# A change to a kernel

A Trainium2 kernel in raw Bass. Each change is traced through the code before it is run; then its result is given, and at the end why.

## The inputs

From the reference program:

~~~python
D_MODEL = 1024
BATCH = 1
SEQ = 256
DEPTH = 2
CHUNK = 64
Q_BLOCK = 128
NORM_EPS = 1e-6
NEG_INF = -1e30
N_EVEN = (DEPTH + 1) // 2
N_ODD = DEPTH // 2
RWKV_HEAD_DIM = 64
RWKV_WIDTH = D_MODEL // 2
RWKV_HEADS = RWKV_WIDTH // RWKV_HEAD_DIM
DECAY_LORA = 64
ICLR_LORA = 64
GATE_LORA = 160
RWKV_GN_EPS = 1e-5 * RWKV_HEAD_DIM
RWKV_SPLITS = (RWKV_WIDTH, 2 * RWKV_WIDTH, 3 * RWKV_WIDTH,
               3 * RWKV_WIDTH + DECAY_LORA, 3 * RWKV_WIDTH + DECAY_LORA + ICLR_LORA)
RWKV_COLS = 3 * RWKV_WIDTH + DECAY_LORA + ICLR_LORA + GATE_LORA
S5_WIDTH = D_MODEL - RWKV_WIDTH
S5_GROUP = 16
S5_GROUPS = S5_WIDTH // S5_GROUP
S5_STATE = 64
S5_DT_MIN = 1e-3
S5_DT_MAX = 1e-1
IN_COLS = RWKV_COLS + S5_WIDTH
MIX_WIDTH = RWKV_WIDTH + S5_WIDTH
DIFF_HEAD_DIM = 64
DIFF_V_DIM = 2 * DIFF_HEAD_DIM
DIFF_HEADS = D_MODEL // DIFF_V_DIM
DIFF_WIDTH = DIFF_HEADS * DIFF_V_DIM
MEM_LEN = 256
MEM_HEADS = 4
MEM_HEAD_DIM = D_MODEL // MEM_HEADS
D_FF = 2816
N_EXPERTS = 8
TOP_K = 2
def setup_inputs(seed=0):
    out = dict(first_inputs(seed))
    for name, value in second_inputs(seed + 1).items():
        if name != "x":
            out[name + "_2"] = value
    return out
def setup_inputs(seed=0):
    import zlib
    import numpy as np
    out = dict(_drawn_inputs(seed))
    spreads = {}
    factors = {'norm_xattn': 4.273,
     'norm_mem': 4.042,
     'xa_q_gain': 4.222,
     'xa_k_gain': 3.902,
     'rw_k_k': 8.0,
     's5_lam_re': 64.0,
     's5_b_glu': 2.932,
     'da_lam_q1': 4.105,
     'norm1_g_2': 5.443,
     'q_norm_g_2': 48.912,
     'k_norm_g_2': 44.296,
     'sg_norm_g_2': 64.0,
     'norm2_g_2': 21.605,
     'moe_b_router': 4.763,
     'sg_b_2': 8.0}
    for name, (base, spread) in spreads.items():
        noise = np.random.default_rng([zlib.crc32(name.encode()), seed]).standard_normal(out[name].shape)
        drawn = base * np.exp(spread * noise) if base else spread * noise
        out[name] = jnp.asarray(drawn.astype(out[name].dtype))
    for name, factor in factors.items():
        out[name] = (out[name] * factor).astype(out[name].dtype)
    return out
~~~

## The kernel

This version passes the check below. Parts that the changes do not touch are left out, as marked.

~~~python
import math
from contextlib import ExitStack
import numpy as np
import concourse.bass as bass
from concourse import mybir
F32 = mybir.dt.float32
F32R = mybir.dt.float32r
I32 = mybir.dt.int32
ALU = mybir.AluOpType
ACT = mybir.ActivationFunctionType
AX = mybir.AxisListType.X
D, S, M, P = 1024, 256, 256, 128
KT = D // P
CH = 256
# ... lines 15 to 20 left out
FF, FFE, NE = 2816, 3584, 8
RING, HALVES = 3, 4
# ... lines 23 to 91 left out
LAYER_W = sum(LAYER_WIDTHS.values())
def offsets(widths):
    at, out = 0, {}
# ... lines 95 to 136 left out
FF_STEPS = FF // CH
# ... lines 138 to 164 left out
class Place:
# ... lines 166 to 178 left out
    def value(self, k, offset=0, scale=1):
        v = (self.n[k] + offset) * scale
        for turn, per, _ in self.loops:
            if per.get(k):
                v = turn * (per[k] * scale) + v
        return v
    def add(self, k, by=1):
        self.n[k] += by
    def step(self, what):
        self.labels.append(what)
        self.add("meet")
        return self.value("meet", scale=3)
def build(nc, small, const, x_t, mem_t, w, out_t):
    ctx = ExitStack()
    with ctx:
# ... lines 194 to 197 left out
        ring = sb("ring", [P, RING, KT * 288])
# ... lines 199 to 212 left out
        def over(name, at, shape, dtype=F32):
# ... lines 214 to 227 left out
        ps = ctx.enter_context(nc.psum_tensor("ps", [P, 8, 512], F32))
        def sm(name, a=0, b=None):
            at, width = SMALL_AT[name]
            return small_sb[:, at + a:at + (width if b is None else b)]
        def lay(l, name, a=0, b=None):
            at, width = LAYER_AT[name]
            at += LAYERS_AT + l * LAYER_W
            return small_sb[:, at + a:at + (width if b is None else b)]
        def cst(name, a=0, b=None):
            at, width = CONST_AT[name]
            return const_sb[:, at + a:at + (width if b is None else b)]
        def slot(i, n=1):
            return arena[:, i:i + n, :].rearrange("p a b -> p (a b)")
        def tiles(ap, n=S):
            return ap.rearrange("p (t n) -> p t n", n=n)
        def flat(t):
            return t[:, :, :].rearrange("p a b -> p (a b)")
        def banks(b, n=1):
            return ps[:, b:b + n, :].rearrange("p a b -> p (a b)")
        def scalars(ap, shape):
            return ap.unsqueeze(2).to_broadcast(shape)
        def repeated(ap, shape):
            return ap.unsqueeze(1).to_broadcast(shape)
        mem_sb = tiles(slot(0, 2))
        aq, ak = tiles(slot(4, 2)), tiles(slot(6, 2))
        av = slot(8, 2).rearrange("p (b n) -> p b n", b=2)
        ae = tiles(slot(10, 2))
        apt = slot(12, 2).rearrange("p (k u n) -> p k u n", k=2, n=P)
        apt4 = slot(12).rearrange("p (k u n) -> p k u n", k=2, n=P)
        bias = tiles(slot(14, 2))
        mem_sq, k_sq, q_sq = tiles(slot(4, 2)), tiles(slot(0, 2)), tiles(slot(14, 2))
        def act_buf(f):
            return tiles(slot(4)[:, (f % 2) * 512:(f % 2) * 512 + 512])
        def silu_buf(f):
            return tiles(slot(5)[:, (f % 2) * 512:(f % 2) * 512 + 512])
        def gate_conv(f):
            return tiles(slot(6)[:, (f % 2) * 512:(f % 2) * 512 + 512])
        def up_conv(f):
            return tiles(slot(7)[:, (f % 2) * 512:(f % 2) * 512 + 512])
        q_root, shift = tiny[:, 32:40], tiny[:, 40:48]
        x_tok = rstd[:, :].rearrange("p (b n) -> p b n", b=2)
        rank_col = route[:, 0:2 * SLOTS].rearrange("p (b s) -> p b s", b=2)
        gate_col = route[:, 32:32 + 2 * SLOTS].rearrange("p (b s) -> p b s", b=2)
        gate_row = route[:, 64:67]
        def raw_piece(n):
            r = n % RAWS
            return ring[:, r, 0:2048] if r < RING else more_raw[:, :]
        def split_piece(n):
            b = n % SPLITS
            if b < 2:
                return [t[:, 2 * b:2 * b + 2, :].rearrange("p a n -> p (a n)") for t in (w_hi, w_lo)]
            return [t[:, b - 2, :] for t in (more_hi, more_lo)]
        def by64(ap):
            return ap.rearrange("p (j n) -> p j n", n=C)
        z12, zg = tiles(slot(0, 3)), tiles(slot(3)[:, 0:3 * S])
        shift_tmp = tiles(slot(4, 3))
        R_, K_, V_, G_, A_, LW_, CL_, KK_ = (slot(i) for i in range(8))
        ar = slot(8, 2).rearrange("p (j n) -> p j n", n=2 * C)
        BE_, KA_, T_, TT_, LT_, MT_, NT_, WT_ = (slot(i) for i in range(10, 18))
        beta, kappa, tri, tri_t = by64(BE_), by64(KA_), by64(T_), by64(TT_)
        neg_lt, m_t, neg_nt, w_t = by64(LT_), by64(MT_), by64(NT_), by64(WT_)
        alpha_tok, beta_tok, kappa_tok, v_tok = by64(K_), by64(BE_), by64(KA_), by64(rstd[:, 0:1024])
        xbuf, uv, tat, ubuf = by64(A_), by64(LW_), by64(CL_), by64(KK_)
        o_t = mix[:, 0:RT, :]
        work = rstd[:, 0:1024]
        state = by64(rstd[:, 1024:1024 + RT * C])
        chunk_decay = tiny[:, 48:64]
        u_t = mix[:, RT:2 * RT, :]
        e_re, e_im = tiles(slot(0, 4)), tiles(slot(4, 4))
        s5b = [tiles(slot(8 + i)) for i in range(8)]
        c_re, c_im = tiles(slot(16)[:, 0:512], 32), tiles(slot(16)[:, 512:1024], 32)
        def s5t(i):
            return tiny[:, 64 + 16 * i:80 + 16 * i]
        x2_hi = over("x2_hi", 0, [P, KT, S], F32R)
        x2_lo = over("x2_lo", 8192, [P, KT, S], F32R)
        qk = tiles(slot(4, 2)[:, 0:5 * S])
        v_tok2 = tiles(slot(5)[:, 256:512], P)
        sv_tok = tiles(slot(5)[:, 512:1024])
        q_r = tiles(slot(6, 2)[:, 0:6 * S])
# ... lines 307 to 313 stand in the diff
        head_root = tiles(rstd[:, S:6 * S])
        sv_root = tiny[:, 6:8]
        q_top, q_shift, q_total = ([tiny[:, 64 + 24 * qb + 8 * i:72 + 24 * qb + 8 * i] for qb in range(2)]
                                   for i in range(3))
        loaded = sem("loaded")
        mem_loaded = sem("mem_loaded")
        arrived = [sem(f"arrived{i}") for i in range(RING)]
        hi_ready = sem("hi_ready")
        lo_ready = sem("lo_ready")
        half_used = sem("half_used")
        chunk_used = sem("chunk_used")
        evacuated = sem("evacuated")
        met = sem("met")
        silu_done = sem("silu_done")
        conv_done = sem("conv_done")
        act_ready = sem("act_ready")
        result_ready = sem("result_ready")
        down_done = sem("down_done")
        squared = sem("squared")
        summed = sem("summed")
        rooted = sem("rooted")
        normed = sem("normed")
        x_high = sem("x_high")
        x_low = sem("x_low")
        mem_squared = sem("mem_squared")
        mem_summed = sem("mem_summed")
        mem_rooted = sem("mem_rooted")
        mem_normed = sem("mem_normed")
        mem_high = sem("mem_high")
        mem_low = sem("mem_low")
        k_squared = sem("k_squared")
        k_summed = sem("k_summed")
        k_rooted = sem("k_rooted")
        k_scaled = sem("k_scaled")
        q_squared = sem("q_squared")
        q_summed = sem("q_summed")
        q_rooted = sem("q_rooted")
        scored = sem("scored")
        shifted = sem("shifted")
        raised = sem("raised")
        probable = sem("probable")
        p_turned = sem("p_turned")
        p_copied = sem("p_copied")
        attended = sem("attended")
        o_high = sem("o_high")
        o_low = sem("o_low")
        heads_squared = sem("heads_squared")
        heads_summed = sem("heads_summed")
        heads_rooted = sem("heads_rooted")
        heads_scaled = sem("heads_scaled")
        heads_turned = sem("heads_turned")
        heads_rotated = sem("heads_rotated")
        pair_scored = sem("pair_scored")
        pair_shifted = sem("pair_shifted")
        pair_raised = sem("pair_raised")
        pair_summed = sem("pair_summed")
        pair_probable = sem("pair_probable")
        pair_turned = sem("pair_turned")
        pair_copied = sem("pair_copied")
        block_attended = sem("block_attended")
        sv_squared = sem("sv_squared")
        sv_normed = sem("sv_normed")
        gating_done = sem("gating_done")
        x2_done = sem("x2_done")
        x2_high = sem("x2_high")
        x2_low = sem("x2_low")
        arena_free = sem("arena_free")
        slots_known = sem("slots_known")
        piece_arrived = [sem(f"piece_arrived{i}") for i in range(RAWS)]
        piece_hi = sem("piece_hi")
        piece_lo = sem("piece_lo")
        piece_used = sem("piece_used")
        gate_silu = sem("gate_silu")
        prod_done = sem("prod_done")
        turned = sem("turned")
        turned_hi = sem("turned_hi")
        turned_lo = sem("turned_lo")
        y_high = sem("y_high")
        y_out = sem("y_out")
        sel_built = sem("sel_built")
        side_done = sem("side_done")
        side_high = sem("side_high")
# ... lines 396 to 401 stand in the diff
            for turn, per, _ in at.loops:
                assert per.get(key, 0) % RING == 0
                if per.get(key):
                    value = turn * (16 * per[key] // RING) + value
            return n % RING, arrived[n % RING], value
        def half_slot(at, half):
            for _, per, _ in at.loops:
                assert per.get("half", 0) % 2 == 0
            return (2 * at.n["half"] + half) % HALVES
        def stream(sp, at, src, width=CH, rows=KT):
# ... lines 412 to 418 stand in the diff
        def stream_columns(sp, at, src, first, last):
            for c in range(first, last, CH):
                stream(sp, at, src[:, c:c + CH])
        def stream_memory(sp, at, l):
            stream_columns(sp, at, w["xa_w_kv"][l], 0, D)
            stream_columns(sp, at, w["xa_w_q"][l], 0, D)
            stream_columns(sp, at, w["xa_w_kv"][l], D, 2 * D)
            stream_columns(sp, at, w["xa_w_o"][l], 0, D)
        def stream_ff(sp, at, gate, up, down):
            for f in range(FF_STEPS):
                stream(sp, at, gate[:, f * CH:(f + 1) * CH])
                stream(sp, at, up[:, f * CH:(f + 1) * CH])
                if f:
                    stream(sp, at, down[(f - 1) * CH:f * CH, :], D, 2)
            stream(sp, at, down[(FF_STEPS - 1) * CH:FF_STEPS * CH, :], D, 2)
        def stream_moe(sp, at):
            moe = w["moe"].rearrange("(e c p) n -> e c p n", c=6 * PER_SLOT, p=P)
            known = None
            def piece(n, g, part):
                e, f = divmod(g, PER_SLOT)
                r = n % RAWS
                if n >= RAWS:
                    sp.wait_ge(piece_lo, n - RAWS + 1)
                if n == RING:
                    sp.wait_ge(arena_free, 1)
                c = 6 * f + part
                src = moe[e, c, :, :] if e < NE else moe[bass.ds(known[e - NE], 1), c, :, :].rearrange(
                    "e p n -> (e p) n")
                sp.dma_start(raw_piece(n), src).then_inc(piece_arrived[r], 16)
            sp.wait_ge(chunk_used, at.n["chunk"])
            for g in range(TURNS):
                if g == NE * PER_SLOT:
                    sp.wait_ge(slots_known, 1)
                    known = [sp.value_load(extra_expert[0:1, i:i + 1], min_val=0, max_val=NE - 1)
                             for i in range(EXTRA)]
                for part in range(4):
                    piece(first_piece(g) + part, g, part)
                if g:
                    for part in range(2):
                        piece(down_piece(g - 1) + part, g - 1, 4 + part)
            for part in range(2):
                piece(down_piece(TURNS - 1) + part, TURNS - 1, 4 + part)
            sp.wait_ge(piece_lo, PIECES)
        def sync_program(sp):
            at = Place()
            sp.dma_start(const_sb[:, :], const).then_inc(loaded, 16)
            sp.dma_start(small_sb[:, :], small).then_inc(loaded, 16)
            sp.dma_start(h[:, :, :], x_t.rearrange("(k p) n -> p k n", p=P)).then_inc(loaded, 16)
            hy = w["hy_w_in"][0]
            stream_columns(sp, at, hy, 0, 3 * RW)
            stream(sp, at, hy[:, 3 * RW:3 * RW + 288], 288)
            stream_columns(sp, at, hy, 3 * RW + 288, 4 * RW + 288)
            stream(sp, at, w["s5_w_glu"][0], RW, 4)
            stream_columns(sp, at, w["hy_w_out"][0], 0, D)
            stream_memory(sp, at, 0)
            stream_ff(sp, at, w["ff_w_gate"][0], w["ff_w_up"][0], w["ff_w_down"][0])
            stream_columns(sp, at, w["da_w_qkv"][0], 0, 3 * D)
            stream_columns(sp, at, w["da_w_o"][0], 0, D)
            stream_memory(sp, at, 1)
            stream_moe(sp, at)
            assert at.n["chunk"] == SECOND, (at.n["chunk"], SECOND)
            for l in range(2):
                for c in (2, 0, 1, 6, 7, 4, 5, 3):
                    stream_columns(sp, at, w["w_in_2"][l], c * CH, (c + 1) * CH)
                stream_columns(sp, at, w["w_out_2"][l], 0, D)
                up = w["ffn_w_up_2"][l]
                stream_ff(sp, at, up[:, 0:FF], up[:, FF:2 * FF], w["ffn_w_down_2"][l])
            sp.wait_ge(result_ready, 1)
            sp.dma_start(out_t.rearrange("(k p) n -> p k n", p=P), h[:, :, :]).then_inc(stored, 16)
            sp.wait_ge(stored, 16)
        mm = nc.tensor.matmul
        def next_chunk(pe, at, k_tiles=KT, width=CH):
            s_, arr, value = chunk_place(at)
            pe.wait_ge(arr, value)
            return ring[:, s_, 0:k_tiles * width].rearrange("p (k n) -> p k n", n=width)
        def used(last, at):
            last.then_inc(chunk_used, 1)
            at.add("chunk")
        def next_half(pe, at, half, width=CH):
            pe.wait_ge(lo_ready, at.value("half", scale=2) + (half + 1))
# ... lines 499 to 510 left out
        def pe_chunk(pe, at, bank, token=False, x=(x_hi, x_lo), ready=None):
# ... lines 512 to 528 left out
        def pe_project(pe, at, n, token=False, ready=None):
            for c in range(n):
                if c >= 4:
                    pe.wait_ge(evacuated, at.value("evac", -3))
# ... lines 533 to 566 left out
        def pe_head_norm(pe, at, sq=mix, table="heads", groups=1, per=1):
# ... lines 568 to 579 left out
        def pe_ff(pe, at):
# ... lines 581 to 595 left out
            def down(f):
                pe.wait_ge(act_ready, at.value("act", 1))
                for half in range(2):
                    ws = next_half(pe, at, half, D)
                    for o in range(KT):
                        cs = slice(o * P, (o + 1) * P)
                        ends = f == FF_STEPS - 1 and half == 1 and o % 2 == 1
# ... lines 603 to 610 left out
            for f in range(1, FF_STEPS):
                gate_up(f)
                down(f - 1)
            down(FF_STEPS - 1)
            at.add("evac", 4)
        def pe_softmax(pe, at, units, unit=lambda u: u):
# ... lines 617 to 633 left out
        def pe_memory(pe, at, l):
# ... lines 635 to 643 left out
            for c in range(4):
                pe.wait_ge(evacuated, at.value("evac", -3))
# ... lines 646 to 649 left out
            for c in range(4):
                pe.wait_ge(evacuated, at.value("evac", -3))
# ... lines 652 to 659 left out
            def scores(hd):
                pe.wait_ge(evacuated, at.value("evac", hd - 3))
# ... lines 662 to 670 left out
            pe.wait_ge(evacuated, at.value("evac"))
# ... lines 672 to 680 left out
            for c in range(4):
                pe.wait_ge(evacuated, at.value("evac", -3))
# ... lines 683 to 692 left out
            pe.wait_ge(evacuated, at.value("evac"))
# ... lines 694 to 896 left out
        def pe_second_mixer(pe, at, l):
            normed_before = 4 * (at.n["norm"] - 1)
            out = {}
            def bank_evacuated(ago):
                pe.wait_ge(evacuated, at.value("evac", 1 - ago))
# ... lines 902 to 968 left out
            def out_half(c, half, ready=None):
                n = 2 * at.n["half"] + 2 * out["ahead"] + half
                pe.wait_ge(lo_ready, n + 1)
# ... lines 972 to 981 left out
                last.then_inc(chunk_used if half else half_used, 1)
# ... lines 983 to 1010 left out
            def free_first(pair):
                if pair == 1:
                    pe.wait_ge(x2_done, 2 * l + 2)
# ... lines 1014 to 1041 left out
        def pe_moe(pe, at):
# ... lines 1043 to 1163 left out
            pe.wait_ge(met, at.step("the experts' sum"))
# ... lines 1165 to 1187 left out
        def copy(o, i, **kw):
            return nc.scalar.activation(o, i, ACT.Copy, **kw)
        def evac_one(eng, at, c, copy_out):
            eng.wait_ge(chunk_used, at.value("chunk", 1))
            copy_out(c, banks(c % 4)).then_inc(evacuated, 1)
# ... lines 1193 to 1204 left out
        def split_hi_half(act, at, half):
            s_, arr, value = chunk_place(at, "fetch")
            if half == 0:
                act.wait_ge(arr, value)
                at.split_chunks.append(at.n["fetch"])
                if at.n["half"] >= 2:
                    act.wait_ge(half_used, at.value("half", -1))
            elif at.n["half"] >= 2:
                act.wait_ge(chunk_used, at.split_chunks[-3] + 1)
# ... lines 1214 to 1221 left out
        def split_lo_half(dve, at, half):
            s_ = at.n["fetch"] % RING
            i = half_slot(at, half)
            dve.wait_ge(hi_ready, at.value("half", scale=2) + (half + 1))
            nc.vector.tensor_tensor(w_lo[:, i, :], ring[:, s_, half * 1024:half * 1024 + 1024], w_hi[:, i, :],
                                    ALU.subtract).then_inc(lo_ready, 1)
# ... lines 1228 to 1233 left out
        def act_project(act, at, n, copy_out=None, ahead=0):
# ... lines 1235 to 1246 left out
        def dve_project(dve, at, n, copy_out=None, ahead=0):
# ... lines 1248 to 1263 left out
        def act_norm(act, at, after=None, ahead=True, split=True):
            n, done = at.n["norm"], at.n["evac"] - 4
            def square(c):
                if after:
                    act.wait_ge(evacuated, done + c + 1)
# ... lines 1269 to 1293 left out
        def act_head_norm(act, at, dim, groups, more=None, into_x=False):
# ... lines 1295 to 1309 left out
        def act_softmax(act, at, scale, units):
# ... lines 1311 to 1322 left out
            copy(slot(12, 2)[:, 0:n], banks(4, 4)[:, 0:n])
            act.drain().then_inc(met, 1)
            act.wait_ge(met, at.step("transposes copied out"))
        def act_memory(act, at, l, ahead):
            n = 4 * l
            def evac(c, into):
                act.wait_ge(chunk_used, at.value("chunk", 1))
                into(c, tiles(ps[:, c, :])).then_inc(evacuated, 1)
                at.add("chunk")
                at.add("evac")
# ... lines 1333 to 1404 left out
        def act_ff(act, at, convolved=False):
            def silu(f):
                if convolved:
                    act.wait_ge(conv_done, at.value("conv", 1))
                    src = gate_conv(f)
                else:
                    act.wait_ge(chunk_used, at.value("chunk", 1))
                    src = tiles(ps[:, 2 * (f % 2), :])
                if f > 1:
                    act.wait_ge(act_ready, at.value("act", -1))
# ... lines 1415 to 1418 left out
            for f in range(1, FF_STEPS):
# ... lines 1420 to 1426 left out
            silu(FF_STEPS - 1)
# ... lines 1428 to 1561 left out
            act.wait_ge(met, at.step("exponentials for lambda"))
            for _ in range(4):
                act_softmax(act, at, 1.0, 4)
                act.drain().then_inc(met, 1)
                act.wait_ge(met, at.step("products with v"))
                act.drain().then_inc(met, 1)
                act.wait_ge(met, at.step("attention output"))
            act_head_norm(act, at, P, 8, into_x=True)
        def act_second_mixer(act, at, l):
            def evac(bank, into):
                act.wait_ge(chunk_used, at.value("chunk", 1))
                into(tiles(ps[:, bank, :])).then_inc(evacuated, 1)
                at.add("chunk")
                at.add("evac")
            def k_v(b):
                activate(head_sq[:, 4, :], b[:, 0, :], ACT.Square).then_inc(heads_squared, 1)
                copy(qk[:, 4, :], b[:, 0, :])
                return copy(v_tok2, tiles(ps[:, 2, S:2 * S], P))
            def queries(c):
                def into(b):
                    activate(head_sq[:, 2 * c:2 * c + 2, :], b, ACT.Square).then_inc(heads_squared, 1)
                    return copy(qk[:, 2 * c:2 * c + 2, :], b)
                return into
            def roots(g):
                act.wait_ge(heads_summed, 3 * l + g + 1)
                o, i = ((head_root[:, 4, :], ps[:, 6, 0:S]) if g == 0 else
                        (head_root[:, 2 * g - 2:2 * g, :], tiles(ps[:, 3 + g, :])))
                act_root(act, o, i, 1.0 / 64, cst("eps")).then_inc(heads_rooted, 1)
            def raise_pair(qb, pair):
                act.wait_ge(pair_shifted, 8 * l + 4 * qb + pair + 1)
                for u in (2 * pair, 2 * pair + 1):
                    last = activate(exps[qb][:, u, :], banks(4, 4)[:, u * S:(u + 1) * S], ACT.Exp, scale=64 ** -0.5,
                                    bias=q_shift[qb][:, u:u + 1])
                last.then_inc(pair_raised, 1)
            def probabilities(pair):
                act.wait_ge(pair_summed, 4 * l + pair + 1)
                for u in (2 * pair, 2 * pair + 1):
                    last = copy(exps[0][:, u, :], exps[0][:, u, :], scale=q_total[0][:, u:u + 1])
                last.then_inc(pair_probable, 1)
            def copy_pairs(qb, to):
                for pair in range(4):
                    act.wait_ge(pair_turned, 8 * l + 4 * qb + pair + 1)
                    copy(exps_t[qb][:, :, 2 * pair:2 * pair + 2, :],
                         ps[:, to[pair], :].rearrange("p (k u n) -> p k u n", k=2, n=P)).then_inc(pair_copied, 1)
            evac(2, k_v)
            split_hi_half(act, at, 0)
            evac(0, queries(0))
            split_hi_half(act, at, 1)
            roots(0)
            split_hi_half(act, at, 0)
            evac(1, queries(1))
            split_hi_half(act, at, 1)
            roots(1)
            split_hi_half(act, at, 0)
            evac(0, lambda b: copy(cc, b))
            split_hi_half(act, at, 1)
            roots(2)
            split_hi_half(act, at, 0)
            evac(1, lambda b: copy(cx, b))
            split_hi_half(act, at, 1)
            split_hi_half(act, at, 0)
            evac(0, lambda b: copy(sv_tok, b))
            split_hi_half(act, at, 1)
            act.wait_ge(sv_squared, l + 1)
            act_root(act, sv_root, sv_root, 1.0 / 256, cst("eps"))
            act.drain()
            for b in range(2):
                last = copy(sv_tok[:, b, :], sv_tok[:, b, :], scale=sv_root[:, b:b + 1])
            last.then_inc(sv_normed, 1)
            for pair in range(4):
                raise_pair(0, pair)
            split_hi_half(act, at, 0)
            evac(1, lambda b: copy(cb, b))
            split_hi_half(act, at, 1)
            for pair in range(4):
                probabilities(pair)
            for pair in range(4):
# ... lines 1639 to 1645 stand in the diff
            copy_pairs(0, (2, 3, 1, 0))
            copy_pairs(1, (6, 7, 2, 3))
            for qb in range(2):
                act.wait_ge(block_attended, 2 * l + qb + 1)
                copy(x2_hi[:, 4:8, qb * P:(qb + 1) * P], tiles(ps[:, 1 - qb, :], P)).then_inc(x2_high, 1)
            split_hi(act, at)
            split_hi(act, at)
            at.add("chunk", 4)
            at.add("evac", 4)
        def act_moe(act, at):
            act.drain().then_inc(met, 1)
            act.wait_ge(met, at.step("normed"))
            def high(n):
                act.wait_ge(piece_arrived[n % RAWS], 16 * (n // RAWS + 1))
                if n >= SPLITS:
                    act.wait_ge(piece_used, n - SPLITS + 1)
                copy(split_piece(n)[0], raw_piece(n)).then_inc(piece_hi, 1)
            def side(which, s, part):
                act.wait_ge(side_done, SIDE_AT[which, s, part])
                if which == "turn":
                    copy(sel_t[:, s % 3, :], ps[:, 7, 0:S])
                    copy(gate_row[:, s % 3:s % 3 + 1], ps[:, 7, S:S + 1]).then_inc(side_free, 1)
                if which == "gather":
                    copy(x_hi[:, 4 * part:4 * part + 4, (s % 2) * P:(s % 2) * P + P],
                         tiles(ps[:, 7, :], P)).then_inc(side_high, 1)
            def gate_to_silu(g):
                act.wait_ge(piece_used, first_piece(g) + 2)
                if g > 1:
                    act.wait_ge(prod_done, g - 1)
                activate(silu[:, g % 2, :], ps[:, g % 2, :], ACT.Silu).then_inc(gate_silu, 1)
            def turned_high(g):
                act.wait_ge(turned, g + 1)
                copy(act_hi[:, g % 2, :, :], tiles(ps[:, 6, :])).then_inc(turned_hi, 1)
            def y_to_high(s):
                act.wait_ge(piece_used, down_piece(PER_SLOT * s + PER_SLOT - 1) + 2)
                if s:
                    act.wait_ge(side_done, SIDE_AT["scatter", s - 1, 3])
                copy(y_hi[:, :], banks(4, 2), scale=gate_row[:, s % 3:s % 3 + 1]).then_inc(y_high, 1)
            high(0)
            high(1)
            act.drain().then_inc(met, 1)
            act.wait_ge(met, at.step("logits, x token-major"))
            copy(rstd[:, :], banks(4, 4))
            act.drain().then_inc(met, 1)
            act.wait_ge(met, at.step("the two largest logits"))
            activate(tiny[:, 100:102], tiny[:, 100:102], ACT.Exp)
            act.drain().then_inc(met, 1)
            act.wait_ge(met, at.step("exponential of their difference, ranks"))
            high(2)
            side("turn", 0, 0)
            side("gather", 0, 0)
            side("gather", 0, 1)
            for g in range(TURNS):
                s, f = divmod(g, PER_SLOT)
                if f == 1 and s + 1 < SLOTS:
                    side("turn", s + 1, 0)
                if f in (2, 3) and s + 1 < SLOTS:
                    side("gather", s + 1, f - 2)
                if f == 1 and s:
                    y_to_high(s - 1)
                n, end = first_piece(g) + 3, min(first_piece(g + 1) + 3, PIECES) if g + 1 < TURNS else PIECES
                for i in range(n, end):
                    high(i)
                    if i == n + 1:
                        if g:
                            turned_high(g - 1)
                        gate_to_silu(g)
            turned_high(TURNS - 1)
            y_to_high(SLOTS - 1)
            act.drain().then_inc(met, 1)
            act.wait_ge(met, at.step("the experts' sum"))
        def scalar_program(act, at):
            act.wait_ge(loaded, 48)
            act_norm(act, at)
            act_project(act, at, 6, lambda c, b: copy(z12[:, 2 * c:2 * c + 2, :], tiles(b)), 2)
            def lora_in(c, b):
                copy(zg[:, 0:2, :], tiles(b))
# ... lines 1723 to 1751 left out
        MUL, ADD, SUB = ALU.mult, ALU.add, ALU.subtract
# ... lines 1753 to 1756 left out
        def dve_norm(dve, at, gain, ahead=True, split=True):
# ... lines 1758 to 1775 left out
        def dve_head_norm(dve, at, src, dst, gain, groups, sq=mix, before=None, after=None):
# ... lines 1777 to 1801 left out
        def residual(dve, at, c, bank=0):
            dve.wait_ge(chunk_used, at.value("chunk", 1))
            nc.vector.tensor_tensor(h[:, 2 * c:2 * c + 2, :], tiles(ps[:, bank + c, :]), h[:, 2 * c:2 * c + 2, :],
                                    ADD).then_inc(evacuated, 1)
            at.add("chunk")
            at.add("evac")
        def dve_softmax(dve, at, biased=None, lam=None):
# ... lines 1809 to 1813 left out
            top, total = tiny[:, 16:24], tiny[:, 24:32]
# ... lines 1815 to 1821 left out
            nc.vector.reduce_sum(total, ae, AX)
            dve.drain()
            nc.vector.reciprocal(total, total)
            dve.drain()
            if lam is not None:
                second = total.rearrange("p (a c b) -> p a c b", c=2, b=2)[:, :, 1, :]
                ts(dve, second, second, lam)
            tt(dve, ae, ae, scalars(total, [P, 8, S]), MUL)
            if lam is not None:
                e4 = slot(10, 2).rearrange("p (a c n) -> p a c n", a=2, c=2)
# ... lines 1832 to 1838 left out
        def dve_memory(dve, at, l, ahead, more):
            n = 4 * l
            top, total = tiny[:, 16:24], tiny[:, 24:32]
# ... lines 1842 to 1855 left out
            def probabilities(hd):
                us = slice(2 * hd, 2 * hd + 2)
                dve.wait_ge(raised, n + hd + 1)
                nc.vector.reduce_sum(total[:, us], ae[:, us, :], AX)
                dve.drain()
                nc.vector.reciprocal(total[:, us], total[:, us])
                dve.drain()
                nc.vector.tensor_tensor(ae[:, us, :], ae[:, us, :], scalars(total[:, us], [P, 2, S]),
# ... lines 1864 to 1915 left out
        def dve_out(dve, at, ahead, more=True):
# ... lines 1917 to 1936 left out
        def dve_step(dve, at, f, taps=None):
# ... lines 1938 to 1944 left out
        def dve_act(dve, at, f, taps=None, between=None):
            up = tiles(ps[:, 2 * (f % 2) + 1, :])
            if taps:
                dve.wait_ge(chunk_used, at.value("chunk", 1))
# ... lines 1949 to 1952 left out
            dve.wait_ge(chunk_used, at.value("chunk", 2))
# ... lines 1954 to 1956 left out
            dve.wait_ge(silu_done, at.value("silu", 1))
# ... lines 1958 to 1965 left out
        def dve_ff(dve, at, taps=None, more=True):
            for f in range(1, FF_STEPS):
                dve_step(dve, at, f, taps=taps)
            dve_act(dve, at, FF_STEPS - 1, taps=taps)
# ... lines 1970 to 1975 left out
            for c in range(4):
                if c < 3:
                    dve.wait_ge(down_done, at.value("down") + c + 1)
                else:
                    dve.wait_ge(chunk_used, at.value("chunk", 1))
                nc.vector.tensor_tensor(h[:, 2 * c:2 * c + 2, :], tiles(ps[:, 4 + c, :]), h[:, 2 * c:2 * c + 2, :],
                                        ADD).then_inc(evacuated, 1)
# ... lines 1983 to 2109 left out
        def dve_s5(dve, at):
# ... lines 2111 to 2146 left out
            w1 = tiles(slot(17)[:, 0:512], 32)
# ... lines 2148 to 2157 left out
            while m < S:
                shape = [P, SP_, m]
                lo, hi = slice(0, m), slice(m, 2 * m)
                t = slot(8, 2).rearrange("p (j n) -> p j n", n=128)[:, :, 0:m]
# ... lines 2162 to 2233 left out
                    nc.vector.tensor_copy(mix[:, 4 * half:4 * half + 4, qb * P:(qb + 1) * P], tiles(banks(0), P))
                    dve.drain().then_inc(met, 1)
                    dve.wait_ge(met, at.step("attention output"))
            dve_head_norm(dve, at, mix, None, lambda t: tiny[:, 5:6], 8, sq=ae)
        def dve_second_mixer(dve, at, l):
            first = at.n["evac"]
            two = [P, 2, S]
            def copied_out(n):
                dve.wait_ge(evacuated, first + n)
            def scale_heads(g):
                dve.wait_ge(heads_rooted, 3 * l + g + 1)
                for t in ((4,), (0, 1), (2, 3))[g]:
                    last = nc.vector.scalar_tensor_tensor(qk[:, t, :], qk[:, t, :], lay(l, "gq" if g else "gk"),
                                                          head_root[:, t, :], MUL, MUL)
                last.then_inc(heads_scaled, 1)
            def rotate(g):
                dve.wait_ge(heads_turned, 3 * l + g + 1)
                ts_ = slice(4, 6) if g == 0 else slice(2 * g - 2, 2 * g)
                upright, turned_ = ((tiles(ps[:, 6, :]), tiles(ps[:, 7, :])) if g == 0 else
                                    (qk[:, ts_, :], tiles(ps[:, 3 + g, :])))
                nc.vector.tensor_tensor(rot[:, ts_, :], turned_, repeated(cst("sin"), two), MUL)
                tt(dve, q_r[:, ts_, :], upright, repeated(cst("cos"), two), MUL)
                nc.vector.tensor_tensor(q_r[:, ts_, :], q_r[:, ts_, :], rot[:, ts_, :], ADD).then_inc(heads_rotated, 1)
            def largest(qb, pair):
                us = slice(2 * pair, 2 * pair + 2)
                dve.wait_ge(pair_scored, 8 * l + 4 * qb + pair + 1)
                nc.vector.reduce_max(q_top[qb][:, us], tiles(ps[:, 4 + pair, :]), AX)
                dve.drain()
                nc.vector.tensor_scalar(q_shift[qb][:, us], q_top[qb][:, us], -(64 ** -0.5), None,
                                        MUL).then_inc(pair_shifted, 1)
            def total(qb, pair):
                us = slice(2 * pair, 2 * pair + 2)
                dve.wait_ge(pair_raised, 8 * l + 4 * qb + pair + 1)
                nc.vector.reduce_sum(q_total[qb][:, us], exps[qb][:, us, :], AX)
                dve.drain()
                last = nc.vector.reciprocal(q_total[qb][:, us], q_total[qb][:, us])
                if qb == 0:
                    last.then_inc(pair_summed, 1)
                else:
                    dve.drain()
                    nc.vector.tensor_tensor(exps[qb][:, us, :], exps[qb][:, us, :], scalars(q_total[qb][:, us], two),
                                            MUL).then_inc(pair_probable, 1)
            def mixed_low(part, src):
                dve.wait_ge(x2_high, 4 * l + part + 1)
                nc.vector.tensor_tensor(x2_lo[:, 2 * part:2 * part + 2, :], src, x2_hi[:, 2 * part:2 * part + 2, :],
                                        SUB).then_inc(x2_low, 1)
            split_lo(dve, at)
            scale_heads(0)
            split_lo_half(dve, at, 0)
            split_lo_half(dve, at, 1)
            scale_heads(1)
            rotate(0)
            split_lo(dve, at)
            scale_heads(2)
            rotate(1)
            split_lo_half(dve, at, 0)
            rotate(2)
            split_lo_half(dve, at, 1)
            copied_out(5)
            tt(dve, cc, cc, cx, MUL)
            dve_conv(dve, c_out, cc, lambda tap, i: lay(l, "cw", 2 * tap + i, 2 * tap + i + 1))
            split_lo_half(dve, at, 0)
            copied_out(6)
            tt(dve, sv_sq, sv_tok, sv_tok, MUL)
            nc.vector.reduce_sum(sv_root, sv_sq, AX).then_inc(sv_squared, 1)
            split_lo_half(dve, at, 1)
            for pair in range(4):
                largest(0, pair)
            for pair in range(4):
                total(0, pair)
            split_lo(dve, at)
            copied_out(7)
            nc.vector.tensor_tensor(c_out, c_out, cb, MUL).then_inc(x2_done, 1)
            dve.wait_ge(gating_done, l + 1)
            for t in range(2):
                nc.vector.scalar_tensor_tensor(tiles(g_out[:, t, :], P), tiles(ps[:, 3, t * S:(t + 1) * S], P),
                                               lay(l, "gsg", t, t + 1),
# ... lines 2311 to 2327 stand in the diff
                nc.vector.tensor_tensor(x2_lo[:, 4:8, cs], tiles(ps[:, 1 - qb, :], P), x2_hi[:, 4:8, cs],
                                        SUB).then_inc(x2_low, 1)
            split_lo(dve, at)
            residual(dve, at, 0, 4)
            split_lo(dve, at)
            residual(dve, at, 1, 4)
            residual(dve, at, 2, 4)
            split_lo(dve, at)
            split_lo_half(dve, at, 0)
            residual(dve, at, 3, 4)
        def dve_moe(dve, at):
            shape = [P, 2, NE]
            def area(i):
                return tiles(tiny[:, 128 + 16 * i:144 + 16 * i], NE)
            def by_block(ap):
                return ap.rearrange("p (b e) -> p b e", b=2)
            logit, worth, first, second = area(0), area(1), area(2), area(3)
            top, mark = tiny[:, 96:98], tiny[:, 98:100]
            diff, p1, p2 = tiny[:, 100:102], tiny[:, 102:104], tiny[:, 104:106]
            chosen, rank, place = (by_block(route[:, 96 + 16 * i:112 + 16 * i]) for i in range(3))
            over_full, count = route[:, 144:152], route[:, 152:160]
            taken = route[:, 160:160 + EXTRA * NE].rearrange("p (i e) -> p i e", i=EXTRA)
            number = route[:, 184:184 + EXTRA]
            picked = by_block(route[:, 192:208])
            def low(n):
                dve.wait_ge(piece_hi, n + 1)
                hi, lo = split_piece(n)
                nc.vector.tensor_tensor(lo, raw_piece(n), hi, SUB).then_inc(piece_lo, 1)
            def take_largest(o, largest):
                nc.vector.reduce_max(largest, logit, AX)
                dve.drain()
                tt(dve, worth, logit, scalars(largest, shape), ALU.is_ge)
                tt(dve, worth, worth, repeated(cst("rev"), shape), MUL)
                nc.vector.reduce_max(mark, worth, AX)
                dve.drain()
                tt(dve, o, worth, scalars(mark, shape), ALU.is_ge)
            def build_selection(s):
                if s > 1:
                    dve.wait_ge(side_done, SIDE_AT["gather", s - 2, 1])
                nc.vector.tensor_scalar(sel[:, s % 2, 0, :], cst("places"), rank_col[:, 0, s:s + 1], None, ALU.is_equal)
                nc.vector.tensor_scalar(sel[:, s % 2, 1, :], cst("places"), rank_col[:, 1, s:s + 1], None,
                                        ALU.is_equal).then_inc(sel_built, 1)
            def side(which, s, part):
                if which == "gather":
                    dve.wait_ge(side_high, 2 * s + part + 1)
                    xs = slice((s % 2) * P, (s % 2) * P + P)
                    nc.vector.tensor_tensor(x_lo[:, 4 * part:4 * part + 4, xs], tiles(ps[:, 7, :], P),
                                            x_hi[:, 4 * part:4 * part + 4, xs], SUB).then_inc(side_free, 1)
                if which == "scatter":
                    dve.wait_ge(side_done, SIDE_AT[which, s, part])
                    nc.vector.tensor_tensor(h[:, 2 * part:2 * part + 2, :], tiles(ps[:, 7, :]),
                                            h[:, 2 * part:2 * part + 2, :], ADD).then_inc(side_free, 1)
            def product(g):
                dve.wait_ge(piece_used, first_piece(g) + 4)
                dve.wait_ge(gate_silu, g + 1)
                if g > 1:
                    dve.wait_ge(turned, g - 1)
                nc.vector.tensor_tensor(prod[:, g % 2, :], silu[:, g % 2, :], ps[:, 2 + g % 2, :],
                                        MUL).then_inc(prod_done, 1)
            def turned_low(g):
                dve.wait_ge(turned_hi, g + 1)
                nc.vector.tensor_tensor(act_lo[:, g % 2, :, :], tiles(ps[:, 6, :]), act_hi[:, g % 2, :, :],
                                        SUB).then_inc(turned_lo, 1)
            def y_to_low(s):
                dve.wait_ge(y_high, s + 1)
                nc.vector.scalar_tensor_tensor(y_lo[:, :], banks(4, 2), gate_row[:, s % 3:s % 3 + 1], y_hi[:, :],
                                               MUL, SUB).then_inc(y_out, 1)
            dve.drain().then_inc(met, 1)
            dve.wait_ge(met, at.step("normed"))
            nc.vector.memset(route[:, :], 0.0)
            low(0)
            dve.drain().then_inc(met, 1)
            dve.wait_ge(met, at.step("logits, x token-major"))
            tt(dve, logit, tiles(ps[:, 0, 0:2 * NE], NE), repeated(sm("b_router"), shape), ADD)
            take_largest(first, top)
            stt(dve, logit, first, -BIG, logit, MUL, ADD)
            take_largest(second, diff)
# ... lines 2405 to 2470 left out
            dve.wait_ge(met, at.step("the experts' sum"))
# ... lines 2472 to 2547 left out
~~~

## The check

Each version is built for the chip and then run in the instruction-level simulator with its race detector on. The run must end, and the outputs must be finite and agree with the reference within bounds. A version can fail by a data race, a semaphore race, a deadlock, NaN or inf, wrong values, a read of memory that it has not written, or a refusal by the build. The simulator fills memory that was never written with NaN and refuses most reads of bytes that still belong to an earlier tile.

## Change 1, to the kernel above

~~~diff
--- before.py
+++ after.py
@@ -307,7 +307,7 @@
         head_sq = tiles(slot(8, 2)[:, 0:5 * S])
         rot = tiles(slot(10, 2)[:, 0:6 * S])
         cc, cx = tiles(slot(12)[:, 0:512]), tiles(slot(12)[:, 512:1024])
-        cb, su = tiles(slot(13)[:, 0:512]), tiles(slot(13)[:, 512:1024])
+        cb = tiles(slot(13)[:, 0:512])
         exps = [tiles(slot(14 + 2 * qb, 2)) for qb in range(2)]
         exps_t = [slot(8 + 2 * qb, 2).rearrange("p (k u n) -> p k u n", k=2, n=P) for qb in range(2)]
         c_out, g_out, sv_sq = mix[:, 0:2, :], mix[:, 2:4, :], mix[:, 4:6, :]
@@ -396,6 +396,7 @@
         side_free = sem("side_free")
         stored = sem("stored")
         SECOND = 14 + 16 + 3 * FF_STEPS + 16 + 16
+        RAW_CHUNKS = (6, 9, SECOND, SECOND + 12 + 3 * FF_STEPS)
         def chunk_place(at, key="chunk"):
             n = at.n[key]
             value = 16 * (n // RING + 1)
@@ -412,7 +413,11 @@
             n = at.n["chunk"]
             s_, arr, _ = chunk_place(at)
             if n >= RING:
-                sp.wait_ge(chunk_used, at.value("chunk", 1 - RING))
+                m = n - RING
+                if m in RAW_CHUNKS:
+                    sp.wait_ge(chunk_used, m + 1)
+                else:
+                    sp.wait_ge(lo_ready, 2 * (m + 1 - sum(r < m for r in RAW_CHUNKS)))
             dst = ring[:, s_, 0:rows * width].rearrange("p (k n) -> p k n", n=width)
             sp.dma_start(dst, src.rearrange("(k p) n -> p k n", p=P)).then_inc(arr, 16)
             at.add("chunk")
@@ -1639,7 +1644,8 @@
                 raise_pair(1, pair)
             act.wait_ge(x2_done, 2 * l + 1)
             copy(x2_hi[:, 0:2, :], c_out).then_inc(x2_high, 1)
-            evac(0, lambda b: copy(su, b))
+            at.add("chunk")
+            at.add("evac")
             act.wait_ge(x2_done, 2 * l + 2)
             copy(x2_hi[:, 2:4, :], g_out).then_inc(x2_high, 1)
             split_hi(act, at)
@@ -2311,17 +2317,18 @@
                                                repeated(lay(l, "sgb", t * P, (t + 1) * P), [P, 2, P]), MUL, ADD)
             for pair in range(4):
                 largest(1, pair)
+            at.add("chunk", 7)
+            at.add("evac", 7)
+            dve.wait_ge(chunk_used, at.value("chunk", 1))
+            nc.vector.tensor_tensor(g_out, tiles(ps[:, 0, :]), g_out, MUL).then_inc(evacuated, 1)
+            dve.drain().then_inc(x2_done, 1)
+            at.add("chunk")
+            at.add("evac")
             mixed_low(0, c_out)
-            total(1, 0)
-            total(1, 1)
-            copied_out(8)
-            nc.vector.tensor_tensor(g_out, g_out, su, MUL).then_inc(x2_done, 1)
-            total(1, 2)
             mixed_low(1, g_out)
-            total(1, 3)
+            for pair in range(4):
+                total(1, pair)
             split_lo(dve, at)
-            at.add("chunk", 8)
-            at.add("evac", 8)
             for qb in range(2):
                 dve.wait_ge(x2_high, 4 * l + 2 + qb + 1)
                 cs = slice(qb * P, (qb + 1) * P)
~~~

### Trace

1. The hunks, in order.
 - Hunk 1 drops `su` (second half of arena slot 13); `cb` keeps its bytes.
 - Hunk 2 adds the Python tuple `RAW_CHUNKS`.
 - Hunk 3 changes SP's wait before it refills a `ring` slot: `chunk_used` for listed chunks, otherwise `lo_ready`.
 - Hunk 4 replaces ScalarE's copy of PSUM bank 0 into `su` by counter steps only.
 - Hunk 5 makes VectorE wait on `chunk_used`, multiply bank 0 into `g_out`, and increment `evacuated` and (through a drain) `x2_done`. It moves `mixed_low` and the four `total(1, pair)` after that, and splits the counter step 8 into 7 + 1.

2. Numbers for `RAW_CHUNKS`. FF_STEPS = 2816/256 = 11, so SECOND = 14+16+33+16+16 = 95 and the tuple is (6, 9, 95, 140). In `sync_program`, chunks 0..5 are the 1536 columns, 6 is the 288-wide chunk, 7 and 8 the next 512 columns, 9 is `s5_w_glu`, 10..13 are `hy_w_out`. A second layer has 8+4+33 = 45 chunks, so 140 is the first chunk of its second turn.

3. Are the listed chunks really unsplit? Chunk 6 has 8*288 = 2304 columns per partition and cannot be two halves of 1024. Chunk 9 has 4 row tiles of 512; `next_chunk` carries `k_tiles` as well as `width`, which fits a direct read of that shape, though the call itself is left out.
 For 95, the printed ScalarE mixer can be counted. It splits nine chunks, and the `half_used` and `split_chunks[-3]` waits leave two chunks of `w_hi`. Twelve mixer chunks minus nine leaves three before the mixer; only two fit, so one is not split. The first split half comes after `evac(2, k_v)` and its second after `evac(0, queries(0))`. That fits chunk 3 replacing chunk 1, with chunks 1 and 2 split ahead and chunk 0 raw. VectorE's ten whole splits are then chunks 3..12, the last of them an FF chunk, followed by half of the next FF chunk. The count agrees with 95 and 140.

4. Refill arithmetic. `m = n - RING`.
 - n = 3: m = 0, `lo_ready >= 2`.
 - n = 9: m = 6, `chunk_used >= 7`.
 - n = 10: m = 7, 2*(8-1) = 14; chunks 0..5 and 7 give 14.
 - n = 95: m = 92, 2*(93-2) = 182.
 - n = 98: m = 95, `chunk_used >= 96`.
 - n = 99: m = 96, 2*(97-3) = 188.
 - n = 143: m = 140, `chunk_used >= 141`.
 The expression counts the split chunks up to and including m, two halves each. `sync_program` enters no loop, so leaving `at.value` aside changes nothing. Whether another chunk in the omitted PE code is read raw cannot be seen.

5. Can the DMA overwrite a ring slot still being read? For a split chunk ScalarE copies to `w_hi` and VectorE waits `hi_ready` before `nc.vector.tensor_tensor(w_lo[:, i, :], ring[...], w_hi[:, i, :], ALU.subtract).then_inc(lo_ready, 1)`. Thus the last half's `lo_ready` follows both readers. `next_half` waits on `lo_ready` and PE then works from the split buffers; PE reading `ring` is the `next_chunk` route, covered by `chunk_used`. The increment sits on the reading instruction, and VectorE is strict FIFO in the Trainium skill's PSUM page, so 2k covers the earlier halves.

6. Can `arrived[s]` become ambiguous? The refill is issued only after the consumer of chunk n passed its own `arr` wait: ScalarE for a split chunk, PE for a raw one. Each slot therefore has one DMA in flight on its semaphore, which also heeds the warning on the Trainium skill's DMA page about two transfers sharing one. Closed by the wait in `split_hi_half` and `next_chunk`.

7. Could the new SP wait hang? Under the old rule `chunk_used >= m+1` implied that PE had consumed every split chunk up to m, which needed the same `lo_ready` value. Given the counts of step 4, the new wait is met no later. The MoE keeps `sp.wait_ge(chunk_used, at.n["chunk"])` at its start and `sp.wait_ge(piece_lo, PIECES)` at its end, so ring use by pieces stays separated.

8. Bank 0 read by VectorE. After `at.add("chunk", 7)` the wait is base+8, the eighth projection, which is what ScalarE's `evac(0, ... su ...)` waited for. `tiles(ps[:, 0, :])` and `g_out` are both [P, 2, 256]; one input is PSUM, the other SBUF, both fp32, output SBUF. That is legal: the PSUM page allows VectorE one PSUM tensor input.

9. Is `g_out` landed before it is read again? The `scalar_tensor_tensor` loop writes it, then four `largest(1, pair)` follow, each with `dve.drain()`. The Trainium skill warns that the implicit pipeline flush is no visibility fence; here explicit drains stand between. After the multiply, `dve.drain().then_inc(x2_done, 1)` covers ScalarE's copy of `g_out`.

10. Two engines increment `evacuated`: can a wait be met by the wrong one? ScalarE now gives 1..7 and VectorE 8..12. VectorE passed `copied_out(7)` before its eighth, so the seven come first. ScalarE's own evacuation counter still advances by `at.add("evac")` and then 4, and VectorE's by 7+1 and four residuals. The totals stay equal.

11. Could PE overwrite bank 0 early, or another engine collide there? The count 8 still means the read finished. `free_first` also makes pair 1 wait `x2_done >= 2*l+2`, now after the bank 0 read, while bank 0 takes pair 3 in `(2, 3, 1, 0)`. ScalarE's preceding bank 0 read, `sv_tok`, was before `copied_out(7)`; its next, `copy_pairs`, follows `x2_done`. The PSUM collision rule is met.

12. Does the reordering make a cycle? VectorE holds back `mixed_low(0)` and every `total(1, …)` until chunk 7 is used. Chunk 7's low halves are the two `split_lo_half` calls around `copied_out(6)`, already issued. PE's transposes of block 1 follow block 0's pair 1, which needs the second `x2_done`, and that formerly needed chunk 7 too; output chunks come later in consumption order. So chunk 7 cannot need the postponed results.
 ScalarE's first `x2_high` needs only `raise_pair(1, …)` and the first `x2_done`, both fed by earlier VectorE work. Its second needs the new multiply, already done. `mixed_low(0)` and `mixed_low(1)` therefore proceed.

13. `pair_probable` is incremented by ScalarE for block 0 and by VectorE for block 1. `total(1, 0)` waits for `pair_raised` of block 1, and ScalarE raises block 1 after the four `probabilities`; order holds. Removing ScalarE's `chunk_used` wait leaves its next `split_hi`, whose buffers have explicit `half_used` and `chunk_used` waits, and the second `x2_done` implies chunk 7 anyway.

14. Weighing: no fault follows from the printed lines. The riskiest access is the early DMA into `ring`, closed by `lo_ready` on the last reader; the remaining doubt is an unlisted raw chunk in omitted PE code. The forecast is a pass.

Verdict before the run: it passes the check (chance of passing: 86 in 100).

### Result

The version passed the check.

## Why change 1 passed

A near version failed with a data race:

~~~text
RaceCondition: Single-core race (core 0)
READ(ring) without proper synchronization with prior op WRITE(ring) that updates arrived2 to 528, but this READ only waited on arrived2 >= 512. The prior op is SDMA packets on HWDGE queue of SP (qSPDynamicHW) engines 0,1,2,3,4,5,6,7,8,9,10,11,12,13,14,15 (#563 on engine 0).
Prior Instruction I-1719 :  SP DMACopy wait:S[lo_ready]>=188 out=[dt.float32@ring_set+4608:[[6912, 128], [256, 8], [1, 256]]] in=[dt.float32@w_in_2_set+1536:[[2048, 128], [262144, 8], [1, 256]]] queue=qSPDynamicHW mode=Copy oob_is_err=True cce_op=AluOpType.bypass single_packet=False ant_dge_precooked=True  update:S[arrived2]+=16
[cut]
~~~

From that version to this one:

~~~diff
--- before.py
+++ after.py
@@ -397,5 +397,5 @@
         stored = sem("stored")
         SECOND = 14 + 16 + 3 * FF_STEPS + 16 + 16
-        RAW_CHUNKS = (6, 9, SECOND + 2, SECOND + 12 + 3 * FF_STEPS + 2)
+        RAW_CHUNKS = (6, 9, SECOND, SECOND + 12 + 3 * FF_STEPS)
         def chunk_place(at, key="chunk"):
             n = at.n[key]
~~~

The easiest place to break is the refill of a `ring` slot whose chunk PE reads directly. Such a chunk has no split, so no `lo_ready` increment of its own follows its last read; the increment on that read is `chunk_used`. This rule comes from the code: `split_lo_half` increments `lo_ready`, while `used` increments `chunk_used`.

In the second mixer the printed splits point to its first chunk, 95, as the raw one: ScalarE's nine splits are chunks 98 to 106, and 96 and 97 are split earlier. The tuple lists `SECOND` = 95 and 140, so SP refills chunk 95's slot after `chunk_used >= 96`.

The near version listed 97 and 142 instead. For n = 98, m = 95 then fell to the other branch: 2*(96-2) = 188, the printed `S[lo_ready]>=188`. That value is reached by 93 split chunks up to 94 plus chunk 96, whose split need not wait for PE's read of 95. The write raises `arrived2` to 16*(98//3+1) = 528, and its source starts at column 1536, chunk order `(2, 0, 1, 6, …)`, so it is chunk 98. The READ had waited for 512, chunk 95's value. The message does not name the reader; it is likely PE's read through `next_chunk`.

For split chunks, the increment on the `w_lo` subtraction follows both readers of `ring`.

On a chip. No chip run of this version is shown, and a pass in the simulator leaves that open.

The trace in hindsight. The forecast was right. Step 3 decided it, by deriving from the split counts that 95 and 140 are the raw chunks; step 4 then gave the refill values, which recount correctly. Steps 3 and 5 leaned on left-out PE lines for the direct reads and the use of the split buffers; the near run's `arrived2` 512 and 528 support chunk 95 being read from `ring`. The doubt in step 14, an unlisted raw chunk, is settled for the simulator by the run that passed.

To carry over. When a buffer's refill wait moves from the last consumer's semaphore to an earlier stage's, find every item that skips that stage, check its exact index, and keep the consumer's semaphore for it.
